# A change to a kernel

A Trainium2 kernel in raw Bass. Each change is traced through the code before it is run; then its result is given, and at the end why.

## The inputs

From the reference program:

~~~python
D_MODEL = 1024
BATCH = 1
SEQ = 256
DEPTH = 2
PLE_DIM = 256
D_FF = 2816
LN_EPS = 1e-5
DEEPNORM_ALPHA = (2 * DEPTH) ** 0.25
DEEPNORM_BETA = (8 * DEPTH) ** -0.25
MACARON_W = 0.5
RW_HEADS = 8
RW_HEAD = 64
RW_WIDTH = RW_HEADS * RW_HEAD
RW_DECAY_LORA = 64
RW_AAA_LORA = 64
RW_GATE_LORA = 160
RW_GN_EPS = 1e-5 * RW_HEAD
GLA_HEADS = 4
GLA_DK = 64
GLA_DV = 128
GLA_GATE_LORA = 16
GLA_GATE_NORM = 16.0
GLA_CHUNK = 64
GDN_HEADS = 4
GDN_DK = 128
GDN_DV = 128
GDN_CONV = 4
GDN_CHUNK = 64
HEAD_NORM_EPS = 1e-6
L2_EPS = 1e-6
N_BRANCH = 3
BRANCH_WIDTH = 512
RW_SPLITS = (RW_WIDTH, RW_WIDTH, RW_WIDTH, RW_DECAY_LORA, RW_AAA_LORA, RW_GATE_LORA)
GLA_SPLITS = (GLA_HEADS * GLA_DK, GLA_HEADS * GLA_DK, GLA_HEADS * GLA_DV, GLA_GATE_LORA, GLA_HEADS * GLA_DV)
GDN_QKV = GDN_HEADS * (2 * GDN_DK + GDN_DV)
GDN_SPLITS = (GDN_QKV, GDN_HEADS, GDN_HEADS, GDN_HEADS * GDN_DV)
RW_IN = sum(RW_SPLITS)
D_IN = sum(GROUP_SPLITS)
GRID_W = 64
CTX_LEN = 256
N_MIXERS = 2
def setup_inputs(seed=0):
    out = dict(first_inputs(seed))
    for name, value in second_inputs(seed + 1).items():
        if name != "x":
            out[name + "_2"] = value
    return out
def setup_inputs(seed=0):
    import zlib
    import numpy as np
    out = dict(_drawn_inputs(seed))
    spreads = {}
    factors = {'rw_w2': 8.0,
     'rw_a0': 8.0,
     'rw_a2': 3.638,
     'rw_k_k': 8.0,
     'rw_k_a': 8.0,
     'rw_r_k': 3.361,
     'rw_gn_g': 8.0,
     'rw_gn_b': 8.0,
     'gla_gk_w2': 8.0,
     'gla_norm_g': 8.0,
     'gdn_a_log': 3.57,
     'gdn_norm_g': 8.0,
     'ctx_2': 2.802,
     'norm_mix_w_2': 3.761,
     'attn_q_norm_2': 8.0,
     'attn_k_norm_2': 8.0,
     'hgrn_out_norm_2': 6.819,
     'norm_ffn_w_2': 3.311}
    for name, (base, spread) in spreads.items():
        noise = np.random.default_rng([zlib.crc32(name.encode()), seed]).standard_normal(out[name].shape)
        drawn = base * np.exp(spread * noise) if base else spread * noise
        out[name] = jnp.asarray(drawn.astype(out[name].dtype))
    for name, factor in factors.items():
        out[name] = (out[name] * factor).astype(out[name].dtype)
    return out
~~~

## The kernel

This version passes the check below. Parts that the changes do not touch are left out, as marked.

~~~python
from contextlib import ExitStack
import numpy as np
import concourse.bass as bass
from concourse import mybir
F32 = mybir.dt.float32
U32 = mybir.dt.uint32
ACT = mybir.ActivationFunctionType
ALU = mybir.AluOpType
AX = mybir.AxisListType
P = 128
D = 1024
KT = D // P
# ... lines 13 to 21 left out
RING = 3
# ... lines 23 to 82 left out
def two_blocks(nc, a, out):
    ctx = ExitStack()
    with ctx:
# ... lines 86 to 245 left out
        ring = sb("ring", [P, RING, 8, 512])
# ... lines 247 to 287 left out
        def gate_rows_at(then):
            return lambda b: then() if b == 2 else None
        block_parts = []
        ffn_blocks = []
        ffn_banks = []
        forget_blocks = []
        forget_banks = []
        def block_due(n):
            return 16 * sum(block_parts[n % RING:n + 1:RING])
        def sp_program(eng):
            sp = Side(eng)
            blocks = [0]
            def load(*parts):
                n = blocks[0]
                eng.wait_ge(block_used, sp.due(block_used))
                for k0, c0, src in parts:
                    kk, w = src.shape[1], src.shape[2]
                    if k0 is None:
                        dst = ring[:, n % RING].rearrange("p k n -> p (k n)")[:, 0:kk * w].rearrange(
                            "p (k n) -> p k n", n=w)
                    else:
                        dst = ring[:, n % RING, k0:k0 + kk, c0:c0 + w]
                    eng.dma_start(dst, src).then_inc(block_landed[n % RING], 16)
                blocks[0] += 1
                block_parts.append(len(parts))
            def ffn(w_gate, g0, w_up, u0, w_down, modulation=None, marks=(), streams=1):
                mine = []
                ffn_blocks.append(mine)
                def loaded():
                    for h in range(2):
                        if len(mine) - 1 - h in marks:
                            modulation(h)
                for b in range(FT // 2):
                    mine.append(blocks[0])
                    load((0, 0, k_rows(w_gate, g0 + 256 * b, 256)), (0, 256, k_rows(w_up, u0 + 256 * b, 256)))
                    loaded()
                for half in range(2 * streams):
                    for k0 in range(0, FT, 8):
                        mine.append(blocks[0])
                        load((0, 0, k_rows(w_down, 512 * (half % 2), 512)[:, k0:min(k0 + 8, FT)]))
                        loaded()
            def wide(w, c0, n):
                for c in range(c0, c0 + n, 512):
                    load((0, 0, k_rows(w, c, min(512, c0 + n - c))))
            first_loads(eng, load, wide, ffn)
            second_loads(load, wide, ffn)
            for tt in range(2):
                eng.wait_ge(left_half_done, tt + 1)
                eng.wait_ge(right_half_done, tt + 1)
                eng.dma_start(out[0, tt * P:(tt + 1) * P, :], xtok[:, tt]).then_inc(result_stored, 16)
            eng.wait_ge(result_stored, 32)
        W = a["w_in"]
        RW0, GLA0, GDN0, GATE0 = 0, 1824, 3376, 5432
        def first_loads(eng, load, wide, ffn):
            homes = [0, 0]
            ring_blocks = iter(ADA_RING)
            def modulation(n):
                for _ in range(n):
                    m = next(ring_blocks)
                    wide(a["ada_w_2"][m // 12], m % 12 * 512, 512)
            def modulation_half(h):
                m = ADA_HOME[homes[h]]
                if homes[h]:
                    eng.wait_ge(ada_half_used[h], homes[h])
                homes[h] += 1
                eng.dma_start(f_ada[:, 4 * h:4 * h + 4], k_rows(a["ada_w_2"][m // 12], m % 12 * 512, 512)[:, 4 * h:4 * h + 4]
                              ).then_inc(ada_landed[h], 16)
            for l in range(DEPTH):
                ffn(a["ffn_w1"][l, 0], 0, a["ffn_w3"][l, 0], 0, a["ffn_w2"][l, 0], modulation_half, HOME_LOADS[2 * l])
                modulation(TRANSITION[l][0].count("ring"))
                load((0, 0, k_rows(W[l], 1536, 288)), (0, 288, k_rows(W[l], GLA0 + 1024, 16)),
                     (0, 304, k_rows(W[l], GDN0 + 1536, 8)))
                wide(W[l], 0, 1536)
                wide(W[l], GLA0, 1024)
                wide(W[l], GLA0 + 1040, 512)
                wide(W[l], GDN0, 1536)
                for n in range(3):
                    wide(W[l], GATE0 + 1024 * n, 1024)
                    if n == 2:
                        wide(W[l], GDN0 + 1544, 512)
# ... lines 368 to 373 stand in the diff
            def __init__(self, eng):
                super().__init__(eng)
                self.blocks = self.ada = self.homes = self.ffns = 0
                self.to_release = 0
                self.landed = {}
            def mm(self, o, lhsT, rhs, start=True, stop=True):
                return self.e.matmul(o, lhsT, rhs, start=start, stop=stop, skip_group_check=True)
            def turn(self, o, x, n=P):
                return self.e.transpose(o, x, ident[0:n, 0:n])
            def idle_turns(self, bank, n):
                for _ in range(n):
                    self.mm(bank[:, 0:P], ident, ident)
            def idle_in(self, ring_, n):
                self.wait_ge(ring_.freed, ring_.next_free())
                self.idle_turns(ring_.banks[ring_.opened % 4], n)
            def release(self, mm):
                if self.to_release:
                    self.to_release -= 1
                    mm.then_inc(block_used, 1)
            def block(self, parts=1):
                n = self.blocks % RING
                self.landed[n] = self.landed.get(n, 0) + 16 * parts
                self.wait_ge(block_landed[n], self.landed[n])
                self.blocks += 1
                return ring[:, n]
            def used(self):
                self.to_release += 1
        def pe_program(eng):
            pe = Tensor(eng)
            pe.sem_inc(block_used, pe.up(block_used, RING))
            pe.wait_ge(ident_landed, pe.due(ident_landed, 16))
            first_pe(pe)
            second_pe(pe)
        def pe_turn_x(pe, tts, banks):
            for tt, src in tts:
                for q in range(2):
                    pe.wait_ge(x_ready, pe.due(x_ready))
                    pe.wait_ge(banks[q].freed, banks[q].next_free())
                    bank = banks[q].free_bank()
                    for k in range(4):
                        kt = 4 * q + k
                        mm = pe.turn(bank[:, k * P:(k + 1) * P], src[:, kt * P:(kt + 1) * P])
                        if k == 0:
                            pe.release(mm)
                        if k == 3:
                            mm.then_inc(banks[q].filled, 1)
        def pe_T(pe, blk, banks, c0, widths, T=SEQ, x=None):
            x = xT if x is None else x
            per = 512 // T
            for g in range(0, len(widths), per):
                pe.wait_ge(banks.freed, banks.next_free())
                bank = banks.free_bank()
                mine = widths[g:g + per]
                for j, w in enumerate(mine):
                    for k in range(KT):
                        mm = pe.mm(bank[0:w, j * T:(j + 1) * T], blk[:, k, c0:c0 + w],
                                   x[:, k, 0:T], k == 0, k == KT - 1)
                        if j == k == 0:
                            pe.release(mm)
                        if j == len(mine) - 1 and k == KT - 1:
                            mm.then_inc(banks.filled, 1)
                    c0 += w
        def pe_tok(pe, blk, banks, c0, w, lhs, tts=(0, 1), K=KT, start=True, last=True, opened=None):
            if opened is None:
                opened = []
                for _ in tts:
                    pe.wait_ge(banks.freed, banks.next_free())
                    opened.append(banks.free_bank())
            for tt, bank in zip(tts, opened):
                for k in range(K):
                    mm = pe.mm(bank[:, 0:w], lhs(k, tt), blk[:, k, c0:c0 + w], start and k == 0, last and k == K - 1)
                    if k == 0:
                        pe.release(mm)
                    if last and k == K - 1:
                        mm.then_inc(banks.filled, 1)
            return opened
        def x_lhs(k, tt):
            return xT[:, k, tt * P:(tt + 1) * P]
        GROUPS = ((0, 4), (4, 8), (8, 11))
        DOWN_ORDER = (1, 2, 6, 5, 3, 4, 7)
# ... lines 454 to 667 left out
        def dve_T(dve, f, t):
# ... lines 669 to 671 left out
            if t < 11:
                B = up_parts(ring[:, n % RING])
                T1, T2, T4 = ffns[f].T_views(t)
            else:
                p0, p1 = GROUPS[(t - 11) % 3]
                B = down_parts(ring[:, n % RING], p1 - p0)
# ... lines 678 to 905 left out
        def act_ln_turn(act, l, n, tt, qs, between=None, product=False, home=False):
            for q in qs:
                act.wait_ge(to_act.filled, to_act.next_filled())
                bank = to_act.filled_bank()
                for k in range(4):
# ... lines 911 to 918 left out
                    if product and q and k == 1:
                        act_ada_product(act, home, act_step)
# ... lines 921 to 936 left out
        def act_transition(act, l, n, early=None, middle=None):
# ... lines 938 to 941 left out
            products = TRANSITION[l][n]
            for kind in products[:-1]:
                act_ada_product(act, kind == "home")
            act_ln_turn(act, l, n, 0, (0, 1), lambda: act_std(act, 1), len(products) > 0, products[-1:] == ("home",))
# ... lines 946 to 951 left out
        def pe_transition(pe, l, n, early=None, middle=None):
            products = TRANSITION[l][n]
            if early:
                early()
            for kind in products[:-1]:
                pe_ada_product(pe, kind == "home")
            pe_turn_x(pe, X2[:1], (to_act, to_act))
            if products:
                pe_ada_product(pe, products[-1] == "home")
# ... lines 961 to 2591 left out
            pool.e.dma_start(p_tok[:], a["p"][l, 0].rearrange("(t p) d -> p t d", p=P)).then_inc(p_landed, 16)
        def pe_ple_turn(pe):
            pe.wait_ge(p_landed, pe.due(p_landed, 16))
            pe.wait_ge(to_act.freed, to_act.next_free())
            bank = to_act.free_bank()
            for k in range(2):
                for tt in range(2):
                    o = k * SEQ + tt * P
                    mm = pe.turn(bank[:, o:o + P], p_tok[:, tt, k * P:(k + 1) * P])
                    if k and tt:
                        mm.then_inc(to_act.filled, 1)
        def pe_ple_projection(pe):
            pe.wait_ge(p_T_ready, pe.due(p_T_ready))
            blk = pe.block()
            wide2 = blk.rearrange("p k n -> p (k n)").rearrange("p (k n) -> p k n", n=D)
            for half in range(2):
                pe_tok(pe, wide2, to_act, half * 512, 512, lambda k, tt: p_T[:, k, tt * P:(tt + 1) * P], K=2)
            pe.used()
        def pe_ple_gate(pe, between_tiles=None, between_halves=None):
            pe.wait_ge(xT_ready, pe.due(xT_ready))
            blocks = [pe.block(), pe.block()]
            for tt in range(2):
                if tt and between_tiles:
                    between_tiles()
                for half, blk in enumerate(blocks):
                    if tt and half and between_halves:
                        between_halves()
                    pe_tok(pe, blk, to_act, 0, 512, x_lhs, (tt,))
                    if tt:
                        pe.used()
        def act_ple_turn(act):
            act.wait_ge(to_act.filled, to_act.next_filled())
            bank = to_act.filled_bank()
            ins = act.e.copy(p_T[:], bank[:].rearrange("p (k t) -> p k t", k=2))
            ins.then_inc(to_act.freed, act.up(to_act.freed))
            act.wait_ge(to_act.freed, act.sent(to_act.freed))
            act.sem_inc(p_T_ready, act.up(p_T_ready))
        def act_ple_keep(act, dst, f, half, tt):
            act.wait_ge(to_act.filled, to_act.next_filled())
            bank = to_act.filled_bank()
            act.e.activation(dst[:, half, tt], bank[:], f).then_inc(to_act.freed, act.up(to_act.freed))
            act.wait_ge(to_act.freed, act.sent(to_act.freed))
        def act_ple_projection(act):
            for half in range(2):
                for tt in range(2):
                    act_ple_keep(act, p_proj, ACT.Identity, half, tt)
        def act_ple_gate(act, between_tiles=None, between_halves=None):
            for tt in range(2):
                for half in range(2):
                    if tt and half and between_halves:
                        between_halves()
                    act_ple_keep(act, p_gate, ACT.Sigmoid, half, tt)
                    act.sem_inc(ple_ready, act.up(ple_ready))
                if tt == 0:
                    if between_tiles:
                        between_tiles()
                    act_prepare_sqrt(act)
                    act_std(act, 1)
        def dve_ple(dve):
            v = nc.vector
            def gated(half, tt, x):
                dve.wait_ge(ple_ready, dve.due(ple_ready))
                ins = v.tensor_tensor(p_gate[:, half, tt], p_gate[:, half, tt], p_proj[:, half, tt], ALU.mult)
                ins.then_inc(dve_step, dve.up(dve_step))
                dve.wait_ge(dve_step, dve.sent(dve_step))
                v.tensor_tensor(x, x, p_gate[:, half, tt], ALU.add).then_inc(dve_step, dve.up(dve_step))
                dve.wait_ge(dve_step, dve.sent(dve_step))
            return gated
        HID = FT * 512 + 1024
        xn = [at(HID, 2, D), at(F_END, 2, D)]
        xn_tiles = [xn[0], at(12 * 512, 2, D)]
        MIX_W, FFN_W, ADA_B = 0, 16, 32
        mod = modp[:, 0:DEPTH * 96].rearrange("p (l a s) -> p l a s", l=DEPTH, s=2)
        Amod = modp[:, 208:272].rearrange("p (l w k s) -> p l w k s", l=DEPTH, w=2, k=KT)
        lbc = modp[:, 272:304]
        lb, omlb = lbc[:, 0:8], lbc[:, 8:16]
        stream_tok = (xtok, ctok)
        SH1, SC1, GT1, SH2, SC2, GT2 = range(6)
        ADA_BLOCKS = DEPTH * 6 * D // 512
        ada_rows = at(arena_cols - 4 * P, 4, P)
# ... lines 2672 to 2680 stand in the diff
        ADA_RING = [n for n, kind in enumerate(ADA_KINDS) if kind == "ring"]
        assert len(ADA_KINDS) == ADA_BLOCKS and len(ADA_HOME) == sum(len(x) for x in HOME_LOADS)
        def ada_streams(i):
            n = ADA_HOME[i]
            return (0, 1) if n // 12 == 0 or n % 12 < 4 else (0,)
        def ada_sum(i, s):
            if i % 2:
                return xT[:, 4 + 2 * s:6 + 2 * s, SEQ:512]
            return f_ada_sum[:, s].rearrange("p (a b) -> p a b", a=2)
        ada_scaled = xT[:, 2:4, SEQ:512]
        def pool_ada(pool, f, after_first=None):
            e = pool.e
            pool.wait_ge(x_sums, x_sums_before(f) + 1)
            first = sum(len(x) for x in HOME_LOADS[:f])
            for i in range(first, first + len(HOME_LOADS[f])):
                if i >= 2:
                    pool.wait_ge(ada_used, i - 1)
                streams = ada_streams(i)
                for h in range(2):
                    pool.wait_ge(ada_landed[h], pool.due(ada_landed[h], 16))
                    for k in range(4 * h, 4 * h + 4):
                        w_ = f_ada[:, k].rearrange("p (a b) -> p a b", a=2)
                        scaled = []
                        for s in streams:
                            last = s == streams[-1]
                            out_ = ada_sum(i, s) if k == 0 else w_ if last else ada_scaled
                            if last and len(streams) == 2:
                                pool.wait_ge(pool_step, scaled[0])
                            e.tensor_scalar(out_, w_, c_wide[:, k, s:s + 1], None, ALU.mult).then_inc(pool_step, pool.up(pool_step))
                            scaled.append(pool.sent(pool_step))
                        for s in streams:
                            if k:
                                pool.wait_ge(pool_step, scaled[s])
                                acc = ada_sum(i, s)
                                e.tensor_tensor(acc, acc, w_ if s == streams[-1] else ada_scaled, ALU.add
                                                ).then_inc(pool_step, pool.up(pool_step))
                        if k:
                            pool.wait_ge(pool_step, pool.sent(pool_step) - len(streams) + 1)
                    pool.wait_ge(pool_step, pool.sent(pool_step))
                    pool.sem_inc(ada_half_used[h], pool.up(ada_half_used[h]))
                pool.sem_inc(ada_summed, pool.up(ada_summed))
                if i == first and after_first:
                    after_first()
        def pe_ada_product(pe, home=False):
            if home:
                pe.wait_ge(ada_summed, pe.due(ada_summed))
                pe.wait_ge(to_act.freed, to_act.next_free())
                bank = to_act.free_bank()
                streams = ada_streams(pe.homes)
                for s in streams:
                    for j in range(4):
                        mm = pe.mm(bank[32 * j:32 * j + 32, 0:P], pick[:, 31 - s:63 - s],
                                   ada_sum(pe.homes, s)[:, j // 2, j % 2 * P:j % 2 * P + P], s == 0, s == streams[-1])
                mm.then_inc(to_act.filled, 1)
                pe.homes += 1
                return
            blk = pe.block()
            pe.wait_ge(to_act.freed, to_act.next_free())
            bank = to_act.free_bank()
            for k in range(KT):
                for j in range(4):
                    mm = pe.mm(bank[32 * j:32 * j + 32, 0:P], c_wide[:, k], blk[:, k, j * P:(j + 1) * P],
                               k == 0, k == KT - 1)
                    if k == j == 0:
                        pe.release(mm)
                    if k == KT - 1 and j == 3:
                        mm.then_inc(to_act.filled, 1)
            pe.used()
        def pe_ada_turn(pe):
            pe.wait_ge(ada_rows_ready, pe.due(ada_rows_ready))
            pe.wait_ge(to_act.freed, to_act.next_free())
            bank = to_act.free_bank()
            pe.turn(bank[:, 0:P], ada_rows[:, pe.ada % 4]).then_inc(to_act.filled, 1)
            pe.ada += 1
        def with_conditions(then, turn, ready):
            def between(b):
                if b == 1:
                    turn()
                if b == 2:
                    ready()
# ... lines 2761 to 2769 left out
        def act_ada_product(act, home=False, done=to_act.freed):
# ... lines 2771 to 2775 left out
            if home:
# ... lines 2777 to 2904 left out
        def act_norm_evict(act, l, which, streams, shared=False):
# ... lines 2906 to 3421 left out
        def pe_forget7(pe, first, count):
# ... lines 3423 to 3437 left out
            for b in range(count):
# ... lines 3439 to 3492 left out
        def dve_forget_T(dve, g):
# ... lines 3494 to 3496 left out
            B = forget_parts(ring[:, n % RING])
# ... lines 3498 to 4141 left out
        def first_pe(pe):
            pe_turn_x(pe, X2, (to_act, to_act))
            for l in range(DEPTH):
                last = l == DEPTH - 1
                ada = [ffn_ada(marks, lambda: pe_ada_product(pe, True), lambda: pe_ada_turn(pe)) for marks in IN_FFN[l]]
# ... lines 4147 to 4158 left out
        def first_act(act):
            act_turn_x(act, X2)
            act.sem_inc(ffn_x_ready, act.up(ffn_x_ready))
            for l in range(DEPTH):
                last = l == DEPTH - 1
                ada = [ffn_ada(marks, lambda: act_ada_product(act, True), lambda: act_ada_turn(act)) for marks in IN_FFN[l]]
# ... lines 4165 to 4293 left out
~~~

## The check

Each version is built for the chip and then run in the instruction-level simulator with its race detector on. The run must end, and the outputs must be finite and agree with the reference within bounds. A version can fail by a data race, a semaphore race, a deadlock, NaN or inf, wrong values, a read of memory that it has not written, or a refusal by the build. The simulator fills memory that was never written with NaN and refuses most reads of bytes that still belong to an earlier tile. The race detector takes semaphore waits and drains, with what follows from them, as order. Queue order serves between TensorE's matmuls and transposes, except in the row-tile case below; on another engine it does not order a compute instruction's write after an earlier compute instruction's read, whatever the distance. It also counts as data races, when nothing orders them, two engines on one PSUM bank and 32-partition quadrant, reads included; two matmuls from different row tiles of one tiling mode into one bank and quadrant; and two Pool instructions in which different Q7 cores both read or both write the same 16 partitions, the cores being counted from each operand's start partition. A wait on an engine's compute instruction covers its earlier compute instructions. Most reads of SBUF or PSUM bytes last written under another tensor's name are refused, padding included.

## Change 1, to the kernel above

~~~diff
--- before.py
+++ after.py
@@ -368,6 +368,7 @@
                     load((None, 0, k_rows(a["w_branch"][l, n], 0, 1024)))
                 wide(a["w_o"][l], 0, 1024)
                 ffn(a["ffn_w1"][l, 1], 0, a["ffn_w3"][l, 1], 0, a["ffn_w2"][l, 1], modulation_half, HOME_LOADS[2 * l + 1])
+                modulation(TRANSITION[l][2].count("ring"))
                 load((None, 0, k_rows(a["ple_w_proj"][l], 0, 1024)))
                 wide(a["ple_w_gate"][l], 0, 1024)
         class Tensor(Side):
@@ -2672,9 +2673,9 @@
         ln_rows = at(arena_cols - 5 * P, P)
         lb_rows = at(arena_cols - 5 * P, P)
         IN_DOWN = 12
-        IN_FFN = (((5, 7, 9), (4, 6, 9)), ((4, 6, 9), (4, 6, 8, 10, IN_DOWN)))
-        TRANSITION = ((("home", "home", "ring", "ring"), (), ("home",) * 3, ()), (("home", "home", "ring"), (), (), ()))
-        HOME_LOADS = ((2, 4, 6, 8, 10), (0, 2, 4, 6, 8, 10), (0, 2, 4, 6, 8), (0, 2, 4, 6, 8))
+        IN_FFN = (((5, 7, 9), (4, 6, 8, 9)), ((4, 6, 8, 9), (4, 6, 8, 10, IN_DOWN)))
+        TRANSITION = ((("ring",) * 3, (), ("ring",) * 2, ()), (("ring",) * 3, (), (), ()))
+        HOME_LOADS = ((2, 4, 6), (0, 2, 4, 6), (0, 2, 4, 6), (0, 2, 4, 6, 8))
         ADA_KINDS = [kind for l in range(DEPTH) for n in range(2)
                      for kind in ("home",) * len(IN_FFN[l][n]) + TRANSITION[l][2 * n]]
         ADA_HOME = [n for n, kind in enumerate(ADA_KINDS) if kind == "home"]
~~~

### Trace

1. The hunks in order.
 - `first_loads` gains `modulation(TRANSITION[l][2].count("ring"))` before the `ple_w_proj` load. It touches `ring`, `block_used` and `block_landed`.
 - `IN_FFN` gains a mark 8 in two FFNs.
 - `TRANSITION` becomes ring-only: 3, 0, 2, 0 and 3, 0, 0, 0.
 - `HOME_LOADS` shrinks to 3, 4, 4, 5 entries. These three constants steer `f_ada`, `ada_sum`, `ada_landed`, `ada_half_used`, `ada_summed`, `ada_used` and the `to_act` banks.

2. Do the build's counts hold? `ADA_BLOCKS` = 2*6*1024/512 = 24. The new kinds are 3 home + 3 ring, 4 home + 2 ring, 4 home + 3 ring, and 5 home, which is 6+6+7+5 = 24. Home indices are 0-2, 6-9, 12-15 and 19-23, or 16; the loads are 3+4+4+5 = 16. Both halves of the assert are met.

3. Does SP draw every ring block once? `ADA_RING` is 3,4,5,10,11,16,17,18. The loads draw 3 at layer 0 n=0, 2 at the new line, 3 at layer 1 n=0 and 0 at its n=2, totalling 8. `next(ring_blocks)` neither runs dry nor leaves a block. Each is 512 columns inside `ada_w_2`, in one part, and `pe.block()` expects one part.

4. Do SP and PE agree on order at layer 0 n=2? PE runs `early()`, then `products[:-1]` (one ring product), `pe_turn_x(pe, X2[:1], ...)`, and the second product. SP sends down blocks, two modulation blocks, `ple_w_proj`, then the gate blocks. If `pe_ple_projection` ran inside `early`, its `pe.block()` would take a modulation block; counts would match and values would be wrong. The call sites in `first_pe` are left out. `pe_ple_projection` first waits on `p_T_ready`, an ACT result of `pe_ple_turn`; that permits turn early and projection later, but does not prove it. The printed lines show no mismatch, so this remains the open point.

5. Can the ring stall there? PE opens with three `block_used` credits. A ring product takes one block, releases one older block at `k == j == 0`, and adds one with `pe.used()`. With one block outstanding it stays at one; `pe_turn_x` releases it at q=0, and the second product leaves one for later work to release. Neither product requires more than three slots. The same ring-product sequence follows the first FFN.

6. Can the home pipeline lock? In the first FFN loads 0,1,2 follow blocks 2,4,6 (second halves one later), products at 5,7,9. Load 2 needs Pool through the matching half of sum 1; no `ada_used` is needed for sums 0 and 1. Sum 2 waits for `ada_used` 1, from product 0 at mark 5.
 In the second FFN homes 3-6 load after blocks 0,2,4,6, products at 4,6,8,9. Load 6 needs a half of sum 5, and sum 5 waits for `ada_used` 4, meaning product 3 at mark 4, whose FFN blocks SP has already issued. Sum 6 waits for 5, product 4 at mark 6. Product 6 at mark 9 needs the halves loaded after blocks 6 and 7. No cycle appears.
 The third FFN is the same with homes 7-10. In the last, load 15 after block 8 needs sum 14, which waits for 13: product 12 at mark 6. That closes as well. The increment lines for `ada_used` are in left-out ACT code.

7. Does the changed parity create a race? Sums alternate `f_ada_sum` and `xT[:, 4:8, SEQ:512]`. Sum i reuses the bytes of sum i-2 behind `pool.wait_ge(ada_used, i - 1)`, one wait per reuse. `f_ada` half h is reloaded behind `ada_half_used[h]`, signalled after Pool waits for all its steps. The Trainium skill states that consecutive Pool instructions are no barrier between cores, and those step waits supply the ordering.

8. Do moved homes change streams? `ada_streams` indexes `ADA_HOME[i]` for Pool and PE alike, so a one-stream sum gets a one-stream product. Homes 0-10 use both; block 19 and later use stream 0. The ring product multiplies `c_wide[:, k]`, yielding all its rows.

9. Do marks 8 and 9 collide? `ffn_ada` is left out, so turn placement is unseen; both engines take the same `marks`. `ada_rows` has four slots, and transition groups shrink from 4,3,3 to 3,2,3. PE products write column tiles `32*j` of one bank with full K, so no row tiles conflict. PSUM use is fenced by `to_act.freed`.

10. Are the results due earlier? `ada_w_2` serves the second stage, and all 24 products still precede it. Counts and waits are consistent. The riskiest access is the first new ring product at layer 0 n=2; `pe.wait_ge(block_landed[n], self.landed[n])` closes its landing, while its place before the projection rests partly on unseen calls. A pass is forecast, with wrong values the main alternative.

Verdict before the run: it passes the check (chance of passing: 75 in 100).

### Result

The version passed the check. It also gave the right result on a Trainium2 chip.

## Why change 1 passed

A near version failed with a semaphore race:

~~~text
SemaphoreRace: PE (I-5378) waits for semaphore $255 block_landed2 >= 464, which can be met by SP (I-227) (incremented it to 464) and also by SP (I-228) (incremented it to 480): on hardware the wait may pass after either.
~~~

From that version to this one:

~~~diff
--- before.py
+++ after.py
@@ -369,4 +369,5 @@
                 wide(a["w_o"][l], 0, 1024)
                 ffn(a["ffn_w1"][l, 1], 0, a["ffn_w3"][l, 1], 0, a["ffn_w2"][l, 1], modulation_half, HOME_LOADS[2 * l + 1])
+                modulation(TRANSITION[l][2].count("ring"))
                 load((None, 0, k_rows(a["ple_w_proj"][l], 0, 1024)))
                 wide(a["ple_w_gate"][l], 0, 1024)
~~~

The easiest break was a ring block that PE takes but SP never loads. `TRANSITION` now has `("ring",) * 2` at layer 0, n=2, so `pe_ada_product` calls `pe.block()` twice there. The line `modulation(TRANSITION[l][2].count("ring"))` makes SP load those two before `ple_w_proj`.

Without it the streams slip by two. Counting SP's blocks with 22 F tiles (2816/128), the second FFN of layer 0 ends at block 58. `ple_w_proj` is then 59, the gate 60 and 61, and block 62 is the two-part gate/up load of layer 1.

PE spends 59 to 62 on one-part blocks: two products, the projection and the first gate block. Slot 2 has received 28 parts before block 62. So `block` adds 16 and PE waits for 464, while SP's two `dma_start` calls reach 464 and 480. These are the message's numbers.

The rule comes from the message: a wait that either of two unordered increments can meet is refused. The Trainium skill gives the ground: with DMAs in flight on one semaphore, early completions can fill the count. With the line, PE and SP agree on the parts of every block.

The trace in hindsight. The forecast was right. Step 3 decided it: eight ring blocks drawn as 3, 2, 3 and 0, with the new line supplying the 2. It checked supply against `ADA_RING` but did not follow what a missing load does to `self.landed`. Step 2's total of 24 and Step 6's waits (1, 4, 5, 13) recount correctly. Step 4's order of product and projection, Step 6's `ada_used` increments and Step 9's turn placement rested on left-out lines. The pass settles Step 4's doubt about the projection taking a modulation block for this version. The near version's later behaviour is not run: its iterator would also hand layer 1 the blocks 10, 11, 16 instead of 16, 17, 18.

To carry over. When work moves onto a shared load ring, match the consumer's sequence of blocks, with each block's part count, against the producer's loads at that place. A missing load shifts every later wait and can first show as a semaphore race far downstream.
